# A change to a kernel

A Trainium2 kernel in raw Bass. Each change is traced through the code before it is run; then its result is given, and at the end why.

## The inputs

From the reference program:

~~~python
D_MODEL = 1024
BATCH = 1
SEQ = 512
DEPTH = 1
DEC_BATCH = 1
DEC_SEQ = 1024
PAST_LEN = 128
GRID_W = 64
N_Q_HEADS = 16
N_KV_HEADS = 4
HEAD_DIM = 64
Q_BLOCK = 128
ROPE_THETA = 10000.0
AXIS_DIM = HEAD_DIM // 2
Q_WIDTH = N_Q_HEADS * HEAD_DIM
KV_WIDTH = N_KV_HEADS * HEAD_DIM
SSM_WIDTH = 512
SSM_GROUP = 16
N_SSM_GROUPS = SSM_WIDTH // SSM_GROUP
SSM_STATE = 64
N_DIRECTIONS = 2
STEP_MIN = 1e-3
STEP_MAX = 1e-1
D_FF = 4 * D_MODEL
EPS = 1e-6
IN_WIDTH = Q_WIDTH + 2 * KV_WIDTH + SSM_WIDTH + 2 * D_MODEL
SPLIT_POINTS = (
    Q_WIDTH,
    Q_WIDTH + KV_WIDTH,
    Q_WIDTH + 2 * KV_WIDTH,
    Q_WIDTH + 2 * KV_WIDTH + SSM_WIDTH,
    Q_WIDTH + 2 * KV_WIDTH + SSM_WIDTH + D_MODEL,
)
kernel_name = "hybrid_gated_s5_axial_gqa_encoder"
_drawn_inputs = setup_inputs
def setup_inputs(seed: int = 0) -> dict:
    key = jax.random.key(seed)
    ks = jax.random.split(key, 24)
    f32 = jnp.float32
    def normal(k, shape, scale):
        return jax.random.normal(k, shape, f32) * scale
    n_idx = jnp.arange(SSM_STATE, dtype=f32)
    lam_shape = (DEPTH, N_DIRECTIONS, N_SSM_GROUPS, SSM_STATE)
    return {
        "x_prompt": jax.random.normal(ks[0], (BATCH, SEQ, D_MODEL), f32),
        "x_sample": jax.random.normal(ks[1], (DEC_BATCH, DEC_SEQ, D_MODEL), f32),
        "norm_mix": 1.0 + normal(ks[2], (DEPTH, D_MODEL), 0.02),
        "w_in": normal(ks[3], (DEPTH, D_MODEL, IN_WIDTH), D_MODEL ** -0.5),
        "q_norm": 1.0 + normal(ks[4], (DEPTH, HEAD_DIM), 0.02),
        "k_norm": 1.0 + normal(ks[5], (DEPTH, HEAD_DIM), 0.02),
        "w_attn_proj": normal(ks[6], (DEPTH, Q_WIDTH, D_MODEL), Q_WIDTH ** -0.5),
        "ssm_lambda_re": -0.5 + normal(ks[7], lam_shape, 0.01),
        "ssm_lambda_im": math.pi * n_idx + normal(ks[8], lam_shape, 0.01),
        "ssm_log_step": jax.random.uniform(ks[9], (DEPTH, N_DIRECTIONS, N_SSM_GROUPS), f32,
                                           math.log(STEP_MIN), math.log(STEP_MAX)),
        "ssm_b_re": normal(ks[10], (DEPTH, N_DIRECTIONS, N_SSM_GROUPS, SSM_STATE, SSM_GROUP), SSM_GROUP ** -0.5),
        "ssm_b_im": normal(ks[11], (DEPTH, N_DIRECTIONS, N_SSM_GROUPS, SSM_STATE, SSM_GROUP), SSM_GROUP ** -0.5),
        "ssm_c_re": normal(ks[12], (DEPTH, N_DIRECTIONS, N_SSM_GROUPS, SSM_GROUP, SSM_STATE), SSM_STATE ** -0.5),
        "ssm_c_im": normal(ks[13], (DEPTH, N_DIRECTIONS, N_SSM_GROUPS, SSM_GROUP, SSM_STATE), SSM_STATE ** -0.5),
        "ssm_d": normal(ks[14], (DEPTH, SSM_WIDTH), 1.0),
        "w_glu_a": normal(ks[15], (DEPTH, SSM_WIDTH, D_MODEL), SSM_WIDTH ** -0.5),
        "w_glu_b": normal(ks[16], (DEPTH, SSM_WIDTH, D_MODEL), SSM_WIDTH ** -0.5),
        "w_out": normal(ks[17], (DEPTH, D_MODEL, D_MODEL), D_MODEL ** -0.5),
        "norm_mlp": 1.0 + normal(ks[18], (DEPTH, D_MODEL), 0.02),
        "w_ff1": normal(ks[19], (DEPTH, D_MODEL, D_FF), D_MODEL ** -0.5),
        "w_ff2": normal(ks[20], (DEPTH, D_FF, D_MODEL), D_FF ** -0.5),
    }
def setup_inputs(seed=0):
    import zlib
    import numpy as np
    out = dict(_drawn_inputs(seed))
    spreads = {}
    factors = {'norm_mix': 8.0, 'q_norm': 8.0, 'k_norm': 8.0, 'ssm_lambda_re': 8.0, 'norm_mlp': 3.251}
    for name, (base, spread) in spreads.items():
        noise = np.random.default_rng([zlib.crc32(name.encode()), seed]).standard_normal(out[name].shape)
        drawn = base * np.exp(spread * noise) if base else spread * noise
        out[name] = __import__('jax').numpy.asarray(drawn.astype(out[name].dtype))
    for name, factor in factors.items():
        out[name] = (out[name] * factor).astype(out[name].dtype)
    return out
~~~

## The kernel

This version passes the check below. Parts that the changes do not touch are left out, as marked.

~~~python
import math
from contextlib import ExitStack
import numpy as np
import concourse.bass as bass
from concourse import mybir
ALU = mybir.AluOpType
ACT = mybir.ActivationFunctionType
AX = mybir.AxisListType
F32 = mybir.dt.float32
F32R = mybir.dt.float32r
P = 128
D_MODEL = 1024
D_FF = 4096
HEAD = 64
NQ, NKV = 16, 4
LEN_A, LEN_B = 512, 1024
TOK = LEN_A + LEN_B
BLK = 512
NBLK = TOK // BLK
KD = D_MODEL // P
# ... lines 21 to 24 left out
GROUPS, GC, STATE = 32, 16, 64
LN_EXP = "natural_log_exp_and_others"
Q_T, K_T, V_T, U_T, GA_T, GS_T = 0, 8, 10, 12, 16, 24
PROJ_T = 32
def f32(ap):
    return ap.bitcast(F32)
# ... lines 31 to 37 left out
QK_T = V_T
CH_A, CH_B = LEN_A // CHUNK, LEN_B // CHUNK
NCH = CH_A + CH_B
BATCH = 4
# ... lines 42 to 48 left out
        sem = lambda name: ctx.enter_context(nc.semaphore(name))
        self.u_v = [sem(f"stored_u_v{s}") for s in range(2)]
        self.gates = [sem(f"stored_gates{c}") for c in range(NBLK)]
        self.y = sem("stored_y")
        self.turn = sem("turn")
        self.attention = [sem(f"stored_attention{s}") for s in range(2)]
        self.stage = [ctx.enter_context(nc.sbuf_tensor(f"stage{s}", [P, TOK], F32)) for s in range(2)]
# ... lines 56 to 58 left out
        sb = lambda name, shape, dt=F32: ctx.enter_context(nc.sbuf_tensor(name, shape, dt))
        sem = lambda name: ctx.enter_context(nc.semaphore(name))
# ... lines 61 to 68 left out
        first, second = f32(self.k1[:, 0, LEN_A:TOK]), f32(block[2])
# ... lines 70 to 78 left out
        self.ones_set = sem("a_ones_set")
        self.max_mm = sem("a_max_mm")
        self.max_found = sem("a_max_found")
        self.y_ready = sem("s_y_ready")
# ... lines 83 to 112 left out
class Ahead:
    N_MIX = 6
    def __init__(self, nc, ctx, mid):
        sb = lambda name, shape, dt=F32: ctx.enter_context(nc.sbuf_tensor(name, shape, dt))
        sem = lambda name: ctx.enter_context(nc.semaphore(name))
        self.v = [sb(f"a_va{i}", [P, LEN_A // P, NKV, P], F32R) for i in range(2)]
        self.y_hi, self.y_lo = (t[:].rearrange("p k h d -> p k (h d)") for t in self.v)
        halves = lambda b: [b[:, i * KD * BLK:(i + 1) * KD * BLK].rearrange("p (k n) -> p k n", k=KD) for i in range(2)]
        self.a_hi, self.a_lo = halves(mid.block[0]), halves(mid.block[1])
        self.h_hi, self.h_lo = halves(mid.block[2])
# ... lines 123 to 128 stand in the diff
        self.mixlo_ready = sem("t_mixlo_ready")
        self.whi_ready = sem("t_whi_ready")
        self.wlo_ready = sem("t_wlo_ready")
# ... lines 132 to 135 left out
    def load_w(self, sp, w_tail, j):
        sp.dma_start(self.w_raw[j][:], w_tail[j]).then_inc(self.w_in_s[j], 16)
# ... lines 138 to 152 left out
def store_outputs(sp, mix_y, y, b_groups, done, chunk_toks=range(CHUNK)):
# ... lines 154 to 160 left out
        sb = lambda name, shape, dt=F32: ctx.enter_context(nc.sbuf_tensor(name, shape, dt))
        self.x_hi, self.x_lo, self.ident = mid.x_hi, mid.x_lo, mid.ident
        self.rs = sb("x_rs", [P, TOK])
        self.w_raw = [sb(f"w_raw{s}", [P, KD, P]) for s in range(2)]
        self.w_hi = [sb(f"w_hi{s}", [P, KD, P], F32R) for s in range(2)]
        self.w_lo = [sb(f"w_lo{s}", [P, KD, P], F32R) for s in range(2)]
# ... lines 167 to 182 left out
def project(nc, st, sh, x_t, w_in, gain, ones_d, qk_gain, head_mean_d, tables_d, lam_d, step_d, b_d, c_d, d_d,
            sign_d, ident_d, proj, roped):
    with ExitStack() as ctx:
        sb = lambda name, shape, dt=F32: ctx.enter_context(nc.sbuf_tensor(name, shape, dt))
        sem = lambda name: ctx.enter_context(nc.semaphore(name))
        x_hi, x_lo, rs, w_raw, w_hi, w_lo, stage = sh.x_hi, sh.x_lo, sh.rs, sh.w_raw, sh.w_hi, sh.w_lo, st.stage
        sq = sb("p1_sq", [P, 2, BLK])
# ... lines 190 to 219 left out
        acc = ctx.enter_context(nc.psum_tensor("p1_acc", [P, 6, BLK], F32))
# ... lines 221 to 225 left out
        w_in_s = [sem(f"p1_w_in{s}") for s in range(2)]
# ... lines 227 to 231 left out
        ln_done = sem("p1_ln_done")
# ... lines 233 to 235 left out
        whi_ready = sem("p1_whi_ready")
        wlo_ready = sem("p1_wlo_ready")
        summed = sem("p1_summed")
        evicted = sem("p1_evicted")
# ... lines 240 to 262 left out
        QK_PAIRS = QK_T // 2
        PAIRS_ = GA_T // 2
        NQK = NBLK * QK_T
        cols = lambda b: slice(b * BLK, (b + 1) * BLK)
        def all_pairs(eng, pair):
            pair(0, False, True)
            pair(1, True, True)
# ... lines 270 to 277 stand in the diff
        def means_due(i, r):
            if is_first(i):
                return (0, 1) if r == 5 else ()
            if isinstance(i, int) and i == 1 and r < 2:
                return (2 * r - 4, 2 * r - 3)
            return (r - MEAN_LAG,)
        ACT_SQ = 5
# ... lines 285 to 291 left out
        with nc.Block() as block:
            @block.sync
            def _(sp):
                def load_w(m, s):
                    sp.dma_start(w_raw[s][:], w_in[m]).then_inc(w_in_s[s], 16)
# ... lines 297 to 332 left out
                def pair(i, behind, own):
                    for r in range(6):
# ... lines 335 to 344 left out
                        if has(i, k, behind, own):
                            sp.wait_ge(lo_ready, 6 * i + (k + 1))
                            rows, tok = place(i, k)
# ... lines 348 to 354 stand in the diff
                for s in range(2):
                    sp.wait_ge(hi_out[s], 16 * (NQK // 2))
# ... lines 357 to 362 stand in the diff
                act.sem_inc(hln_done, 1)
                act.wait_ge(gain_in, 16)
                act.wait_ge(eps_set, 2)
                def high(s, count):
                    act.wait_ge(w_in_s[s], count)
                    act.activation(w_hi[s][:], w_raw[s][:], ACT.Copy).then_inc(whi_ready, 1)
                def split(b, k):
                    act.wait_ge(x_in[b][k // 2], 16 if b < 2 else 32)
                    act.activation(x_hi[b][:, k], x_tile(b, k), ACT.Identity,
                                   scale=g[:, k:k + 1]).then_inc(xhi_ready, 1)
# ... lines 373 to 400 left out
                def pair(i, behind, own):
                    first = is_first(i)
                    if behind and not own:
                        act.wait_ge(angle_ready, 1)
                        act.activation(mag[:], z[:, 0], ACT.Exp).then_inc(polar_ready, 1)
                        act.activation(sh.ratio[:], z[:, 0], ACT.Exp, scale=float(CHUNK)).then_inc(polar_ready, 1)
                        act.activation(unit[:, 0, 1], ang[:, 0], ACT.Sin).then_inc(polar_ready, 1)
# ... lines 408 to 414 stand in the diff
                            act.wait_ge(evicted, 6 * i + (6 + r + 1))
                            if not first or r >= 2:
                                act.wait_ge(hmean_ready, 6 * i + (r - 1))
                            act.activation(sq[:, r % 2], stage[r // 3][:, cols(r % 3)],
                                           ACT.Square).then_inc(hsq_ready, 1)
                        k = r - MEAN_LAG
                        if has(i, k, behind, own):
# ... lines 422 to 427 left out
                            act.activation(head_rs[:, k % 2], head_rs[:, k % 2], ACT.Exp,
                                           scale=-0.5).then_inc(hrs_ready, 1)
# ... lines 430 to 537 left out
            def _(dve):
# ... lines 539 to 592 left out
                def pair(i, behind, own, kinds=(0, 0)):
                    first = is_first(i)
                    for r in range(6):
# ... lines 596 to 601 left out
                        dve.tensor_tensor(stage[s][:, cols(b)], acc[:, r], rs[:, cols(b)],
                                          ALU.mult).then_inc(evicted, 1)
# ... lines 604 to 606 left out
                        if has(i, k, behind, own):
                            rope(i, k, kinds[int(k >= 0)])
                        if has(i, k - 1, behind, own):
# ... lines 610 to 616 stand in the diff
                    def link(ins):
                        n_link[0] += 1
# ... lines 619 to 637 left out
                pair(1, True, True)
                with dve.Fori(2, K_T // 2) as i:
# ... lines 640 to 646 stand in the diff
                def x_means(b):
                    if b == 0:
                        pe.wait_ge(ones_in, 16)
                    if b == 2:
                        pe.wait_ge(ln_done, 2)
# ... lines 652 to 689 left out
def gates_and_states(nc, st, sh, mid, ps, w_in, proj, mix, roped):
    with ExitStack() as ctx:
        sb = lambda name, shape, dt=F32: ctx.enter_context(nc.sbuf_tensor(name, shape, dt))
        sem = lambda name: ctx.enter_context(nc.semaphore(name))
        N = BATCH * NCH
        W = BATCH * 8 * GC
        R_OUT = 32 + GC
        w_raw, w_hi, w_lo = sh.w_raw, sh.w_hi, sh.w_lo
        gate = sb("s_gate", [P, 2, BLK])
# ... lines 699 to 722 left out
        S_BANK, Y_BANK, G_BANK = 0, 4, 6
# ... lines 724 to 739 left out
        y_done = sem("s_y_done")
        y_ready = mid.y_ready
        w_in_s = [sem(f"g_w_in{s}") for s in range(2)]
        whi_ready = sem("g_whi_ready")
        wlo_ready = sem("g_wlo_ready")
        summed = sem("g_summed")
        evicted = sem("g_evicted")
        stored = st.gates
        BATCHES = GROUPS // BATCH
# ... lines 749 to 751 left out
        class Batch:
            def __init__(self, i, o):
                self.i, self.o, self.par = i, o, o % 2
            def times(self, m, c):
                return self.o * m + c if self.i is None else self.i * (2 * m) + (self.o * m + c)
            def next(self):
                return Batch(self.i, self.o + 1)
# ... lines 759 to 766 left out
        with nc.Block() as block:
            @block.sync
            def _(sp):
# ... lines 770 to 776 left out
                                         ).then_inc(u_in[b.par], 16)
# ... lines 778 to 783 stand in the diff
                for s in range(2):
                    sp.wait_ge(st.u_v[s], 16 * (GA_T - QK_T) // 2)
                load_u(Batch(None, 0))
                def batch(b, first, last):
                    def store_gate(r):
# ... lines 789 to 803 stand in the diff
                                     resp[:, :, 7 - s:15 - s].rearrange("p g l c -> p g (l c)")
                                     ).then_inc(local_in, 16)
                    store_gate(3)
                    if not last:
                        sp.wait_ge(y_out, b.times(PER_U, 16))
# ... lines 809 to 824 left out
                mid.place_max(sp, 1, 1)
# ... lines 826 to 835 stand in the diff
                                   ps[:, Y_BANK:Y_BANK + 2, 0:2 * NCH].rearrange("p b (g k) -> p b g k", g=2),
                                   ACT.Gelu_apprx_tanh).then_inc(y_ready, 1)
                def decays(b):
                    act.wait_ge(in_ready, b.times(1, 1))
# ... lines 840 to 870 left out
                act.wait_ge(h_ready, BATCHES)
                act.activation(st.stage[0][:], sh.rs[:], ACT.Copy)
# ... lines 873 to 879 stand in the diff
                    n_link = [(0, 12, 18)[part]]
                    def link(ins):
                        n_link[0] += 1
                        ins.then_inc(g_done, 1)
                        pool.wait_ge(g_done, b.times(G_LINKS, n_link[0]))
                    if part == 0:
                        pool.wait_ge(par_ready, b.times(1, 1))
# ... lines 887 to 902 left out
                def batch(b, first, last):
                    def low(s):
                        pool.wait_ge(whi_ready, b.times(2, s + 3))
                        pool.tensor_tensor(w_lo[s][:], w_raw[s][:], f32(w_hi[s][:]),
                                           ALU.subtract).then_inc(wlo_ready, 1)
                    if not last:
                        low(0)
                        for part in range(3):
                            rotations(b.next(), part)
# ... lines 912 to 917 stand in the diff
            @block.vector
# ... lines 919 to 1022 left out
            def _(pe):
                pe.sem_inc(y_done, 1)
                flat = lambda t: t.rearrange("p l c -> p (l c)")
                def gate_tile(b, r):
                    s, c = divmod(r, NBLK)
                    if c == 0:
                        pe.wait_ge(whi_ready, b.times(2, s + 1))
                        pe.wait_ge(wlo_ready, b.times(2, s + 1))
                    pe.wait_ge(evicted, b.times(GB, r + 1))
                    for k in range(KD):
# ... lines 1033 to 1047 stand in the diff
                        outputs(Batch(b.i, b.o - 1))
                    pe.wait_ge(in_ready, b.times(1, 1))
                    for x in range(2):
                        for j in range(BATCH):
                            mm = pe.transpose(ps[:, S_BANK + x, j * P:(j + 1) * P], flat(in_t[x][:, j]), sh.ident[:])
                        mm.then_inc(t_done, 1)
# ... lines 1054 to 1057 left out
                    for j in range(BATCH):
                        for x in range(2):
                            mm = pe.matmul(ps[:, S_BANK + j, x * NCH:(x + 1) * NCH], in_w[:, x, j], u[b.par][:, j],
# ... lines 1061 to 1064 left out
                    for j in range(BATCH):
                        for x in range(2):
                            mm = pe.matmul(ps[0:R_OUT, Y_BANK, j * P:(j + 1) * P], bbar_b[:, x, j],
# ... lines 1068 to 1071 left out
                def first_max(u_):
                    pe.wait_ge(mid.q_in[u_], 48)
                    for j in range(4):
                        if u_ and j < 2:
                            pe.wait_ge(evicted, BATCHES * GB + 2)
                        elif u_:
                            pe.wait_ge(mid.max_found, 2 + j - 1)
                        pe.matmul(ps[:, first_bank(u_, j)], mid.max_query(u_, j), mid.k1[:, u_, 0:LEN_A],
                                  start=True, stop=True).then_inc(mid.max_mm, 1)
                all_batches(pe, batch)
# ... lines 1082 to 1089 stand in the diff
                    mid.turn_v(pe, ps[:, S_BANK + 2 + i], i)
QKP = 4
LAG = 3
def attention(nc, st, mid, fore, ps, roped, mix_y, mix, mix_t, w_tail):
    with ExitStack() as ctx:
        sb = lambda name, shape, dt=F32: ctx.enter_context(nc.sbuf_tensor(name, shape, dt))
        sem = lambda name: ctx.enter_context(nc.semaphore(name))
        k1, k2, q1, q2, nmax = mid.k1, mid.k2, mid.q1, mid.q2, mid.nmax
        v1, v2 = ([fore.v[i], sb(f"a_v{i + 1}", [P, LEN_B // P, NKV, P], F32R)] for i in range(2))
# ... lines 1099 to 1106 stand in the diff
        v_turned = mid.v_turned
        q_in, nmax_in, max_mm, max_found = mid.q_in, mid.nmax_in, mid.max_mm, mid.max_found
        stored = st.attention
        v1_ready = sem("a_v1_ready")
        v2_ready = sem("a_v2_ready")
        scored = sem("a_scored")
        exp_done = sem("a_exp_done")
# ... lines 1114 to 1122 stand in the diff
                self.v1, self.v2 = v1[v], v2[v]
        A = Seq(0, 0, LEN_A // P, 4, 0, 0, 0)
        B = Seq(16, 16 * A.n, LEN_B // P, 8, LEN_A // P, 1, 1)
        SEQS = (A, B)
# ... lines 1127 to 1132 left out
        LN_STEP, RDEN_STEP, SCALE_STEP = LAG, LAG + 1, LAG + 2
# ... lines 1134 to 1140 left out
        def wait_plo(eng, quad, s, back):
            if s == 1:
                eng.wait_ge(plo_dve, quad + (1 if back else 2))
# ... lines 1144 to 1150 stand in the diff
            c, half = divmod(i, 2)
            return t[min(c, 1)][:, max(4 * c - 4, 0):max(4 * c - 4, 0) + 4, 2 * half:2 * half + 2, 0:HEAD]
# ... lines 1153 to 1156 left out
        def left_over(sq, off):
            return range(off // sq.n, -1, -1)
# ... lines 1159 to 1162 left out
        with nc.Block() as block:
            @block.sync
            def _(sp):
                def store(u, kv, head, blk):
                    sp.wait_ge(normed, u + 3)
                    sp.dma_start(mix[head][:, bass.ds(blk * BLK, BLK)], o[kv % 2][:]).then_inc(stored[kv % 2], 16)
# ... lines 1169 to 1189 left out
                for sq in SEQS:
                    n_blk = sq.iters // 4
                    for bi in range(n_blk):
# ... lines 1193 to 1216 left out
                        if sq is A:
                            iteration(1, False, False)
                            iteration(2, False, False)
                        else:
# ... lines 1221 to 1230 stand in the diff
                def four_steps(i):
                    for s, phi_done, n in ((0, phi_dve, 1), (2, phi_dve, 2), (3, phi_act, 2)):
                        pool.wait_ge(phi_done, 2 * i + n)
                        pool.wait_ge(pv_done, QKP * i + (s + 1))
                        pool.tensor_tensor(p_lo[s][:], p32[s][:], f32(p_hi[s][:]),
                                           ALU.subtract).then_inc(plo_pool, 1)
# ... lines 1237 to 1240 left out
                for n in range(4):
                    four_steps(FIRST_B + 6 + n)
                    part = slice(2 * n, 2 * n + 2)
                    low = pool.tensor_tensor(fore.w_lo[0][:, part], fore.w_raw[0][:, part],
                                             f32(fore.w_hi[0][:, part]), ALU.subtract)
                low.then_inc(fore.wlo_ready, 1)
                with pool.Fori(FIRST_B + 10, FOURS) as i:
# ... lines 1248 to 1255 stand in the diff
                def ln_sums(u, s):
                    act.wait_ge(normed, u + 1)
                    act.activation(den[s][:], ps[HEAD:P, O_BANK + s], ACT.Ln).then_inc(ln_done, 1)
                def exp_sums(u, s):
                    act.wait_ge(ln_done, u + 1)
                    act.activation(den[s][:], den[s][:], ACT.Exp, scale=-1.0).then_inc(rden_done, 1)
                for i in range(2):
                    split_v(i)
                for sq in SEQS:
                    def iteration(it, last):
                        for kv in range(NKV):
                            for kt in range(sq.n):
# ... lines 1268 to 1270 left out
                                act.activation(p32[kt % QKP][:], ps[:, ST_BANK + kt % 2], ACT.Exp,
                                               scale=HEAD ** -0.5).then_inc(exp_done, 1)
# ... lines 1273 to 1291 left out
                                if d:
                                    act.wait_ge(pv_done, step + (1 + QKP - LAG))
                                    ln_sums(it * 4 + (sq.u0 + kv - d), (kv + d) % 2)
                                d = due(sq, RDEN_STEP, it, kv, kt)
                                if d:
# ... lines 1297 to 1303 stand in the diff
                        exp_sums(last_unit - d, (1 + d) % 2)
            @block.vector
            def _(dve):
                dve.sem_inc(normed, 2)
                dve.sem_inc(plo_dve, 1)
                def find_max(sq, u, s, j):
# ... lines 1310 to 1314 left out
                    dve.tensor_reduce(nmax[s][:, j:j + 1], src, AX.X if sq is A else AX.XY, ALU.max,
                                      negate=True).then_inc(max_found, 1)
                def low_v(i):
                    dve.wait_ge(v1_ready, i + 1)
                    dve.tensor_tensor(v_place(v2, i), v_from(i), f32(v_place(v1, i)),
# ... lines 1320 to 1326 stand in the diff
                    dve.wait_ge(stored[s], half)
                    dve.tensor_tensor(o[s][:], ps[0:HEAD, O_BANK + s], den[s][:],
                                      ALU.mult).then_inc(normed, 1)
                for sq in SEQS:
                    def iteration(it, last):
                        for kv in range(NKV):
                            for kt in range(sq.n):
# ... lines 1334 to 1350 left out
                                if d:
                                    scale_out(it * 4 + (sq.u0 + kv - d), (kv + d) % 2)
                                ahead = next_seq(sq, last, kv)
                                if ahead:
                                    per = sq.n // 4
# ... lines 1356 to 1362 stand in the diff
                pe.sem_inc(pv_done, QKP)
                def max_part(sq, u, s, kt):
# ... lines 1365 to 1370 left out
                    mm = pe.matmul(ps[:, bank], mid.max_query(s, j),
# ... lines 1372 to 1374 left out
                def output(sq, unit, s, kt, step, quad):
                    wait_plo(pe, quad, kt % QKP, False)
                    if kt == 0:
                        pe.wait_ge(normed, unit + 1)
                    out = ps[:, O_BANK + s % 2]
                    first, last = kt == 0, kt == sq.n - 1
                    pe.matmul(out, sq.v1[:, kt, s], p_hi[kt % QKP][:], start=first, stop=False)
                    pe.matmul(out, sq.v2[:, kt, s], p_hi[kt % QKP][:], start=False, stop=False)
                    pe.matmul(out, sq.v1[:, kt, s], p_lo[kt % QKP][:], start=False,
# ... lines 1384 to 1391 stand in the diff
                            ahead, s_ahead = unit + 2, (kv + 2) % 4
                            sq_ahead = next_seq(sq, last, kv)
                            n_of = lambda k: it + (sq.u0 // 4 + 1 + (1 if k >= NKV else 0))
                            pe.wait_ge(nmax_in[kv], n_of(kv) * 16)
                            pe.wait_ge(q_in[kv], n_of(kv) * 48)
                            if sq_ahead is not sq and sq_ahead:
                                pe.wait_ge(k_first_in[1], 32 * NKV)
                            if sq_ahead:
                                pe.wait_ge(q_in[s_ahead], n_of(kv + 2) * 48)
                            for kt in range(sq.n):
                                step = it * (4 * sq.n) + (sq.s0 + kv * sq.n + kt)
                                tile = sq.kt0 + kt
                                pe.wait_ge(exp_done, step + 1)
# ... lines 1405 to 1407 left out
                                pe.matmul(out, k2[0:HEAD + 1, kv, keys], q2[kv][0:HEAD + 1], start=False,
                                          stop=True).then_inc(scored, 1)
# ... lines 1410 to 1416 stand in the diff
                                    for part in range(sq_ahead.n // sq.n):
                                        max_part(sq_ahead, ahead, s_ahead, kt * (sq_ahead.n // sq.n) + part)
                                i = v_part(V_TURN, sq, it, kv, kt)
                                if i is not None:
# ... lines 1421 to 1429 left out
                    for kt in range(sq.n - LAG, sq.n):
                        output(sq, sq.u0 + 4 * sq.iters - 1, 3, kt, sq.s0 + (4 * sq.iters - 1) * sq.n + kt,
                               four(sq, sq.iters - 1, 3, kt))
# ... lines 1433 to 1439 stand in the diff
        h_hi, h_lo, y_hi, y_lo, a_hi, a_lo = fore.h_hi, fore.h_lo, fore.y_hi, fore.y_lo, fore.a_hi, fore.a_lo
        x1 = sb("t_x1", [P, KD, BLK])
        w_raw = fore.w_raw
        w_hi = fore.w_hi + [sb("t_whi1", [P, KD, P], F32R)]
        w_lo = fore.w_lo + [sb("t_wlo1", [P, KD, P], F32R)]
# ... lines 1445 to 1450 left out
        rs = sb("t_rs", [P, BLK])
# ... lines 1452 to 1459 stand in the diff
        w_in_s, mixhi_ready, mixlo_ready = fore.w_in_s, fore.mixhi_ready, fore.mixlo_ready
        whi_ready, wlo_ready = fore.whi_ready, fore.wlo_ready
# ... lines 1462 to 1469 left out
        merge_step = sem("t_merge_step")
# ... lines 1471 to 1473 left out
        x1_ready = sem("t_x1_ready")
# ... lines 1475 to 1477 left out
        sq_step = sem("t_sq_step")
        mean_done = sem("t_mean_done")
        ln_done = sem("t_ln_done")
# ... lines 1481 to 1485 left out
        alo_ready = sem("t_alo_ready")
        f2_added = sem("t_f2_added")
# ... lines 1488 to 1491 left out
        N_MIX, chunk = fore.N_MIX, fore.chunk
# ... lines 1493 to 1498 left out
        gates = proj[GA_T:GS_T + KD].rearrange("(t m) p n -> m p t n", t=2)
        with nc.Block() as block:
            @block.sync
            def _(sp):
                def load_w(j, s):
                    sp.dma_start(w_raw[s][:], w_tail[j]).then_inc(w_in_s[s], 16)
                def next_w(b, j, s):
                    sp.wait_ge(wlo_ready, b * TAIL_T + j + 3)
                    load_w(j + 2, s)
                sp.sem_inc(y_out, 16)
                for c in range(NBLK):
                    sp.wait_ge(st.gates[c], 16 * (2 * KD) + 16)
                for s in range(2):
# ... lines 1512 to 1517 stand in the diff
                        sp.wait_ge(sg_ready, b * KD + 1)
                    else:
                        sp.wait_ge(mixlo_ready, b * N_MIX + c - 1)
# ... lines 1521 to 1571 left out
            def _(pool):
                def low(i, s):
                    pool.wait_ge(whi_ready, 2 * i + (s + 1))
                    pool.wait_ge(w_in_s[s], 16 * i + 16)
                    pool.tensor_tensor(w_lo[s][:], w_raw[s][:], f32(w_hi[s][:]),
                                       ALU.subtract).then_inc(wlo_ready, 1)
                low(0, 1)
                with pool.Fori(1, NBLK * TAIL_T // 2 + 1) as i:
                    for s in range(2):
# ... lines 1581 to 1587 stand in the diff
                def w_high(b, j, s):
                    act.wait_ge(w_in_s[s], b * (8 * TAIL_T) + (j - s) * 8 + 16)
                    act.wait_ge(summed, b * TAIL_T + j + 1)
                    act.activation(w_hi[s][:], w_raw[s][:], ACT.Copy).then_inc(whi_ready, 1)
# ... lines 1592 to 1597 left out
                def one_block(b, more_blocks):
# ... lines 1599 to 1625 left out
                    for kind, q, j0 in SECT:
# ... lines 1627 to 1652 left out
                        elif more_blocks and (kind, q) in PREFETCH:
                            for i in range(PAIRS):
                                pair(i)
                                c = PREFETCH[kind, q] + i
                                if c < N_MIX:
                                    act.wait_ge(summed, b * TAIL_T + H_FREE + 2)
                                    act.wait_ge(mix_in[c % 2], b * 48 + (c // 2 + 1) * 16)
                                    act.activation(chunk(c)[1], g_raw[c % 2][:], ACT.Copy).then_inc(mixhi_ready, 1)
                        else:
                            with act.Fori(0, PAIRS) as i:
                                pair(i)
# ... lines 1664 to 1673 stand in the diff
                    _, hi, lo = chunk(c)
                    dve.wait_ge(mixhi_ready, b * N_MIX + c + 1)
                    dve.tensor_tensor(lo, src, f32(hi), ALU.subtract).then_inc(mixlo_ready, 1)
# ... lines 1677 to 1682 stand in the diff
                    with dve.Fori(0, KD // 2) as i:
                        for s in range(2):
                            mm = b * KD + 2 * i + s
# ... lines 1686 to 1688 left out
                            dve.wait_ge(mhi_ready, mm + 1)
# ... lines 1690 to 1755 left out
            def _(pe):
# ... lines 1757 to 1760 left out
                def product(bank, s, x_hi, x_lo, k0=0, n=KD, each=None, done=True):
                    for k in range(n):
                        if each:
                            each(k)
                        mm = three_products(pe, ps[:, bank], w_hi[s][:, k0 + k], w_lo[s][:, k0 + k],
                                            x_hi[:, k], x_lo[:, k], k == 0, k == n - 1)
                    if done:
                        mm.then_inc(summed, 1)
# ... lines 1769 to 1772 left out
                def one_block(b, more_blocks):
                    with pe.Fori(0, KD // 2) as i:
                        for s in range(2):
                            pe.wait_ge(mixlo_ready, b * N_MIX + 2)
                            pe.wait_ge(f2_added, b * (4 * KD) + 2)
                            m = b * KD + 2 * i + s
                            pe.wait_ge(merge_step, m * 3 + 3)
# ... lines 1780 to 1788 stand in the diff
                            pe.wait_ge(x1_ready, b * KD + 2 * i + (s + 1))
                            product(O_BANK + s, s, a_hi[0], a_lo[0], each=(
                                lambda k: pe.wait_ge(mlo_ready, b * KD + k + 2))
                                if first and s == 0 else None)
# ... lines 1793 to 1816 left out
def encoder_layer(nc, ap, y_t):
    scratch = lambda name, shape: nc.dram_tensor(name, shape, F32).ap()
    proj = scratch("proj_scratch", [PROJ_T, P, TOK])
    roped = scratch("roped_scratch", [2, NQ + NKV, HEAD, TOK])
    mix = scratch("mix_scratch", [12, P, TOK])
    with ExitStack() as sems:
        st = Stores(nc, sems)
        mids = sems.enter_context(ExitStack())
        bank_use = sems.enter_context(ExitStack())
        mid = Middle(nc, mids, st)
        with ExitStack() as ctx:
            sh = Shared(nc, ctx, mid)
            project(nc, st, sh, ap["x_t"], ap["w_in_t"], ap["norm_mix_t"], ap["model_mean"], ap["qk_gain"],
                    ap["head_mean"], ap["rope"], ap["lam"], ap["log_step"], ap["ssm_b"], ap["ssm_c"],
                    ap["ssm_d_t"], ap["direction"], ap["identity"], proj, roped)
            banks = bank_use.enter_context(nc.psum_tensor("banks", [P, 8, BLK], F32))
            gates_and_states(nc, st, sh, mid, banks, ap["w_in_t"], proj, mix, roped)
# ... lines 1834 to 1841 stand in the diff
def tail_stream(w_attn, w_glu_a, w_glu_b, w_out, w_ff1, w_ff2):
# ... lines 1843 to 1893 left out
    y_t = nc.dram_tensor("y_t", (NBLK, P, KD, BLK), F32, kind="ExternalOutput").ap()
# ... lines 1895 to 1902 left out
~~~

## The check

Each version is built for the chip and then run in the instruction-level simulator with its race detector on. The run must end, and the outputs must be finite and agree with the reference within bounds. A version can fail by a data race, a semaphore race, a deadlock, NaN or inf, wrong values, a read of memory that it has not written, or a refusal by the build. The simulator fills memory that was never written with NaN and refuses most reads of bytes that still belong to an earlier tile.

## Change 1, to the kernel above

~~~diff
--- before.py
+++ after.py
@@ -123,6 +123,10 @@
         self.w_raw = [sb(f"t_wraw{s}", [P, KD, P]) for s in range(2)]
         self.w_hi = [sb("t_whi0", [P, KD, P], F32R)]
         self.w_lo = [sb("t_wlo0", [P, KD, P], F32R)]
+        self.den = [sb(f"a_den{s}", [HEAD, BLK]) for s in range(2)]
+        self.ln_done = sem("a_ln_done")
+        self.rden_done = sem("a_rden_done")
+        self.normed = sem("a_normed")
         self.w_in_s = [sem(f"t_w_in{s}") for s in range(2)]
         self.first_in = sem("t_first_in")
         self.mixhi_ready = sem("t_mixhi_ready")
@@ -270,8 +274,10 @@
             with eng.Fori(2, QK_PAIRS) as i:
                 pair(i, True, True)
             pair(QK_PAIRS, True, False)
-            with eng.Fori(QK_PAIRS + 1, PAIRS_) as i:
+            for i in range(QK_PAIRS + 1, PAIRS_):
                 pair(i, False, False)
+        def is_last(i):
+            return isinstance(i, int) and i == PAIRS_ - 1
         def is_first(i):
             return isinstance(i, int) and i == 0
         MEAN_LAG, ROPE_LAG, LO_LAG = 2, 3, 4
@@ -348,7 +354,7 @@
                             sp.dma_start(rows_of(1)[rows, tok], f32(r_lo[:, k % 2])).then_inc(lo_out[k % 2], 16)
                     if behind and not own:
                         sp.dma_start(bb_in, b_d).then_inc(b_in, 16)
-                    for s in range(2) if not own else ():
+                    for s in range(1 if is_last(i) else 2) if not own else ():
                         sp.wait_ge(evicted, 6 * i + (6 + 3 * s + 3))
                         sp.dma_start(proj[2 * i + s], stage[s][:]).then_inc(stored[s], 16)
                 all_pairs(sp, pair)
@@ -357,6 +363,7 @@
                     sp.wait_ge(lo_out[s], 16 * (NQK // 2))
                 sp.wait_ge(b_in, 16)
                 sp.wait_ge(cc_in, 16)
+                sp.wait_ge(w_in_s[1], 16 * (PAIRS_ + 1))
             @block.scalar
             def _(act):
                 act.preload_act_table_set(LN_EXP)
@@ -408,7 +415,7 @@
                         act.activation(unit[:, 0, 0], ang[:, 1], ACT.Sin, scale=-1.0,
                                        bias=half_pi[:, 0:1]).then_inc(polar_ready, 1)
                     for r in range(6):
-                        if r in (2, 5):
+                        if r == 2 or r == 5 and not is_last(i):
                             act.wait_ge(summed, 6 * i + (r + 1))
                             high(r // NBLK, 16 * i + 32)
                         if has(i, r, behind, own):
@@ -610,7 +617,7 @@
                             low_half(i, k - 1)
                         if has(i, k, behind, own):
                             rope_sum(i, k)
-                        if b == 2 and not (first and r == 2):
+                        if b == 2 and not (first and r == 2) and not (is_last(i) and r == 5):
                             low(s, 2 * i + (s + 3))
                 def angles():
                     n_link = [0]
@@ -640,7 +647,7 @@
                     pair(i, True, True)
                 pair(K_T // 2, True, True, (0, 1))
                 pair(QK_PAIRS, True, False, (1, 1))
-                with dve.Fori(QK_PAIRS + 1, PAIRS_) as i:
+                for i in range(QK_PAIRS + 1, PAIRS_):
                     pair(i, False, False)
             @block.tensor
             def _(pe):
@@ -778,6 +785,7 @@
                 def store_y(b):
                     sp.wait_ge(y_ready, b.times(1, 2))
                     store_outputs(sp, y_dst, u[b.par], group_slice(b), y_out)
+                sp.dma_start(proj[GA_T - 1], st.stage[1][:]).then_inc(st.u_v[1], 16)
                 sp.sem_inc(y_out, 16)
                 for c in range(NBLK):
                     sp.sem_inc(stored[c], 16)
@@ -789,15 +797,20 @@
                         sp.wait_ge(evicted, b.times(GB, r + 3))
                         sp.dma_start(proj[b.times(2, GA_T + r // NBLK)][:, cols(r % NBLK)],
                                      gate[:, r % 2]).then_inc(stored[r % NBLK], 16)
+                    def load_w(s):
+                        sp.wait_ge(wlo_ready, b.times(2, s + 1))
+                        sp.dma_start(w_raw[s][:], w_in[b.times(2, GA_T + 2 + s)]).then_inc(w_in_s[s], 16)
                     if not last:
-                        for s in range(2):
-                            sp.wait_ge(wlo_ready, b.times(2, s + 1))
-                            sp.dma_start(w_raw[s][:], w_in[b.times(2, GA_T + 2 + s)]).then_inc(w_in_s[s], 16)
+                        load_w(0)
+                        if not first:
+                            load_w(1)
                     store_gate(0)
                     if not first:
                         store_y(Batch(b.i, b.o - 1))
                     store_gate(1)
                     store_gate(2)
+                    if first:
+                        load_w(1)
                     sp.wait_ge(resp_ready, b.times(1, 1))
                     for s in range(CHUNK):
                         sp.dma_start(local[s * GC:(s + 1) * GC],
@@ -826,10 +839,11 @@
                 mid.load_v(sp, proj, 1, slice(LEN_A, TOK))
             @block.scalar
             def _(act):
+                act.sem_inc(evicted, 2)
+                act.sem_inc(whi_ready, 1)
+                act.sem_inc(y_ready, 1)
                 act.preload_act_table(ACT.Gelu_apprx_tanh)
-                act.sem_inc(whi_ready, 2)
-                act.sem_inc(evicted, 2)
-                act.sem_inc(y_ready, 1)
+                act.activation(w_hi[1][:], w_raw[1][:], ACT.Copy).then_inc(whi_ready, 1)
                 def gelu(b):
                     act.wait_ge(y_done, b.times(1, 2))
                     act.activation(u[b.par].rearrange("p (b g) k -> p b g k", b=2),
@@ -873,7 +887,7 @@
                 gelu(Batch(None, BATCHES - 1))
             @block.gpsimd
             def _(pool):
-                pool.sem_inc(wlo_ready, 2)
+                pool.sem_inc(wlo_ready, 1)
                 POWERS = (16, 32, 64)
                 G_LINKS = 6 * len(POWERS) + 1
                 def rotations(b, part):
@@ -912,6 +926,8 @@
                         low(1)
                 for part in range(3):
                     rotations(Batch(None, 0), part)
+                pool.wait_ge(whi_ready, 2)
+                pool.tensor_tensor(w_lo[1][:], w_raw[1][:], f32(w_hi[1][:]), ALU.subtract).then_inc(wlo_ready, 1)
                 all_batches(pool, batch)
                 pool.wait_ge(summed, BATCHES * GB - 1)
                 pool.memset(f32(mid.k2[HEAD:HEAD + 1]), 1.0).then_inc(mid.ones_set, 1)
@@ -1033,15 +1049,16 @@
                         mm = three_products(pe, ps[:, G_BANK + r % 2], w_hi[s][:, k], w_lo[s][:, k],
                                             sh.x_hi[c][:, k], sh.x_lo[c][:, k], k == 0, k == KD - 1)
                     mm.then_inc(summed, 1)
-                def outputs(b):
+                def outputs(b, groups_=range(BATCH)):
                     pe.wait_ge(local_in, b.times(16 * CHUNK, 16 * CHUNK))
                     pe.wait_ge(h_ready, b.times(1, 1))
-                    for j in range(BATCH):
+                    for j in groups_:
                         out = ps[:, Y_BANK + j // 2, (j % 2) * NCH:(j % 2 + 1) * NCH]
                         pe.matmul(out, local[:, j], u[b.par][:, j], start=True, stop=False)
                         pe.matmul(out, flat(out_w[:, 0, j]), groups(gin[0])[:, j], start=False, stop=False)
                         mm = pe.matmul(out, flat(out_w[:, 1, j]), groups(gin[1])[:, j], start=False, stop=True)
-                    mm.then_inc(y_done, 1)
+                    if j == BATCH - 1:
+                        mm.then_inc(y_done, 1)
                 def batch(b, first, last):
                     gate_tile(b, 0)
                     if not first:
@@ -1082,8 +1099,9 @@
                 pe.wait_ge(mid.k_first_in[0], 32)
                 pe.wait_ge(resp_ready, BATCHES)
                 first_max(0)
+                outputs(Batch(None, BATCHES - 1), range(BATCH // 2))
                 first_max(1)
-                outputs(Batch(None, BATCHES - 1))
+                outputs(Batch(None, BATCHES - 1), range(BATCH // 2, BATCH))
                 pe.wait_ge(mid.v_in, 32)
                 pe.wait_ge(mid.max_found, 2 + 4)
                 for i in range(2):
@@ -1099,8 +1117,7 @@
         p32 = [sb(f"a_p32{s}", [P, BLK]) for s in range(QKP)]
         p_hi = [sb(f"a_phi{s}", [P, BLK], F32R) for s in range(QKP)]
         p_lo = [sb(f"a_plo{s}", [P, BLK], F32R) for s in range(QKP)]
-        den = [sb(f"a_den{s}", [HEAD, BLK]) for s in range(2)]
-        o = st.o
+        den, o = fore.den, st.o
         ST_BANK, O_BANK, MX_BANK = 0, 2, 4
         V_BANK = (O_BANK, O_BANK + 1, MX_BANK, MX_BANK + 1, MX_BANK, MX_BANK + 1)
         k_first_in, k_in, ones_set = mid.k_first_in, mid.k_in, mid.ones_set
@@ -1114,9 +1131,7 @@
         phi_dve, phi_act = sem("a_phi_dve"), sem("a_phi_act")
         plo_dve, plo_pool = sem("a_plo_dve"), sem("a_plo_pool")
         pv_done = sem("a_pv_done")
-        ln_done = sem("a_ln_done")
-        rden_done = sem("a_rden_done")
-        normed = sem("a_normed")
+        ln_done, rden_done, normed = fore.ln_done, fore.rden_done, fore.normed
         class Seq:
             def __init__(self, u0, s0, n, iters, kt0, blk0, v):
                 self.u0, self.s0, self.n, self.iters, self.kt0, self.blk0 = u0, s0, n, iters, kt0, blk0
@@ -1144,7 +1159,7 @@
             else:
                 eng.wait_ge(plo_pool, 3 * quad + ((0, None, 1, 2)[s] + (1 if back else 4)))
         V_TURN = {(1, 2): 2, (1, 3): 3, (2, 2): 4, (2, 3): 5}
-        V_SPLIT = {(1, 3): 2, (2, 0): 3, (2, 3): 4, (3, 0): 5}
+        V_SPLIT = {(1, 2): 2, (1, 3): 3, (2, 2): 4, (2, 3): 5}
         def v_part(table, sq, it, kv, kt):
             return table.get((kv, kt)) if sq is A and isinstance(it, int) and it == 0 else None
         def v_place(t, i):
@@ -1221,10 +1236,14 @@
                             with sp.Fori(1, 3) as g:
                                 iteration(g, False, False)
                         iteration(3, False, True)
-                    store(sq.u0 + 4 * sq.iters - 1, NKV - 1, NQ - 1, sq.blk0 + n_blk - 1)
+                    if sq is A:
+                        store(sq.u0 + 4 * sq.iters - 1, NKV - 1, NQ - 1, sq.blk0 + n_blk - 1)
             @block.gpsimd
             def _(pool):
-                for t, value in ((v1[0], 1.0), (v2[0], 0.0), (v1[1], 1.0)):
+                for t, value in ((v1[0], 1.0), (v2[0], 0.0), (v1[1], 1.0), (v2[1], 0.0)):
+                    if t is v2[1]:
+                        for c in range(NBLK):
+                            pool.wait_ge(st.gates[c], 16 * (2 * KD) + 16)
                     pool.memset(f32(t[:, :, :, HEAD:P]), value).then_inc(ones_set, 1)
                 pool.sem_inc(plo_pool, 3)
                 pool.sem_inc(fore.wlo_ready, 2)
@@ -1248,8 +1267,8 @@
                     four_steps(i)
             @block.scalar
             def _(act):
+                act.sem_inc(exp_done, 2)
                 act.preload_act_table_set(LN_EXP)
-                act.sem_inc(exp_done, 2)
                 def split_v(i):
                     act.wait_ge(v_turned, i + 1)
                     act.activation(v_place(v1, i), v_from(i), ACT.Copy).then_inc(v1_ready, 1)
@@ -1297,7 +1316,7 @@
                                     exp_sums(it * 4 + (sq.u0 + kv - d), (kv + d) % 2)
                     for_iterations(act, sq, iteration)
                     last_unit = sq.u0 + 4 * sq.iters - 1
-                    for d in left_over(sq, RDEN_STEP):
+                    for d in left_over(sq, RDEN_STEP) if sq is A else ():
                         if d in left_over(sq, LN_STEP):
                             act.wait_ge(pv_done, sq.s0 + 4 * sq.iters * sq.n + QKP)
                             ln_sums(last_unit - d, (1 + d) % 2)
@@ -1320,7 +1339,6 @@
                                       ALU.subtract).then_inc(v2_ready, 1)
                 for i in range(2):
                     low_v(i)
-                dve.memset(f32(v2[1][:, :, :, HEAD:P]), 0.0).then_inc(ones_set, 1)
                 def scale_out(u, s):
                     dve.wait_ge(rden_done, u + 1)
                     half = (u - s) * 8
@@ -1356,7 +1374,7 @@
                                     if kt % per == per - 1:
                                         find_max(ahead, it * 4 + (sq.u0 + kv + 2), (kv + 2) % 4, kt // per)
                     for_iterations(dve, sq, iteration)
-                    for d in left_over(sq, SCALE_STEP):
+                    for d in left_over(sq, SCALE_STEP) if sq is A else ():
                         scale_out(sq.u0 + 4 * sq.iters - 1 - d, (1 + d) % 2)
             @block.tensor
             def _(pe):
@@ -1384,8 +1402,7 @@
                               stop=last).then_inc(pv_done, 1)
                 for n, sq in enumerate(SEQS):
                     pe.wait_ge(k_in[n], (16, 32 + 16 * NKV)[n])
-                    if sq is A:
-                        pe.wait_ge(ones_set, 1)
+                    pe.wait_ge(ones_set, (1, 5)[n])
                     def iteration(it, last):
                         for kv in range(NKV):
                             unit = it * 4 + (sq.u0 + kv)
@@ -1410,7 +1427,7 @@
                                 if sq is A and isinstance(it, int) and it == 0:
                                     if kv == 0 and kt == LAG:
                                         pe.wait_ge(v2_ready, 2)
-                                        pe.wait_ge(ones_set, 5)
+                                        pe.wait_ge(ones_set, 3)
                                     if kv >= 2 and kt < 2:
                                         pe.wait_ge(v2_ready, 2 * kv - 1 + kt)
                                 if sq_ahead:
@@ -1433,7 +1450,7 @@
 TAIL_T = 2 * KD + KD + 2 * (D_FF // P)
 QUART = 8
 MLP_ORDER = [("f1", 0), ("f1", 1), ("f2", 0), ("f1", 2), ("f2", 1), ("f1", 3), ("f2", 2), ("f2", 3)]
-def tail(nc, st, fore, mix, proj, x_t, w_tail, gain, ones_d, y_t):
+def tail(nc, st, fore, ps, mix, proj, x_t, w_tail, gain, ones_d, y_t):
     with ExitStack() as ctx:
         sb = lambda name, shape, dt=F32: ctx.enter_context(nc.sbuf_tensor(name, shape, dt))
         sem = lambda name: ctx.enter_context(nc.semaphore(name))
@@ -1452,8 +1469,8 @@
         gn = sb("t_gain", [P, KD])
         eps = sb("t_eps", [P, 1])
         ones = sb("t_ones", [P, P])
-        ps = ctx.enter_context(nc.psum_tensor("t_ps", [P, 8, BLK], F32))
-        A_BANK, G_BANK, O_BANK, F1_BANK, F2_BANK, MEAN = 0, 2, 6, 0, 2, 4
+        A_BANK, G_BANK, O_BANK, F1_BANK, F2_BANK, MEAN = 0, 4, 2, 0, 2, 4
+        LAST_BANK, LAST_UNIT, s_last = 3, NBLK * NQ - 1, 1
         const_in = sem("t_const_in")
         eps_set = sem("t_eps_set")
         act_turn = sp_turn = st.turn
@@ -1512,6 +1529,9 @@
                     sp.dma_start(g_raw[s][:], gates[s][:, :, 0:BLK]).then_inc(g_in[s], 16)
                 sp.dma_start(gn[:], gain).then_inc(const_in, 16)
                 sp.dma_start(ones[:], ones_d).then_inc(const_in, 16)
+                sp.wait_ge(fore.normed, LAST_UNIT + 3)
+                sp.dma_start(mix[0:8].rearrange("t p n -> (t p) n")[D_MODEL - HEAD:D_MODEL, TOK - BLK:TOK],
+                             st.o[s_last][:]).then_inc(st.attention[s_last], 16)
                 def mix_chunk(b, c):
                     s, blk = c % 2, bass.ds(b * BLK, BLK)
                     if c < 2:
@@ -1581,7 +1601,10 @@
                         low(i, s)
             @block.scalar
             def _(act):
-                act.preload_act_table(ACT.Sigmoid)
+                act.activation(fore.den[s_last][:], ps[HEAD:P, LAST_BANK], ACT.Ln).then_inc(fore.ln_done, 1)
+                act.wait_ge(fore.ln_done, LAST_UNIT + 1)
+                act.activation(fore.den[s_last][:], fore.den[s_last][:], ACT.Exp,
+                               scale=-1.0).then_inc(fore.rden_done, 1)
                 act.sem_inc(relu_ready, 2)
                 for sem_ in (sg_ready, mhi_ready, ahi_ready):
                     act.sem_inc(sem_, 1)
@@ -1664,10 +1687,11 @@
                 all_blocks(act, one_block)
             @block.vector
             def _(dve):
+                dve.sem_inc(f2_added, 2)
+                dve.sem_inc(merge_step, 6)
                 dve.memset(eps[:], EPS).then_inc(eps_set, 1)
-                for s_ in (x1_ready, alo_ready, f2_added, sq_step):
+                for s_ in (x1_ready, alo_ready, sq_step):
                     dve.sem_inc(s_, 2)
-                dve.sem_inc(merge_step, 6)
                 for s_ in (merged32, mlo_ready, tsq_ready):
                     dve.sem_inc(s_, 1)
                 def mix_low(b, c, src):
@@ -1677,6 +1701,11 @@
                 for c in range(2, N_MIX):
                     for k in range(2):
                         fore.low(dve, c, k)
+                    if c == 2:
+                        dve.wait_ge(fore.rden_done, LAST_UNIT + 1)
+                        dve.wait_ge(st.attention[s_last], 16 * (NBLK * NQ // 2 - 1))
+                        dve.tensor_tensor(st.o[s_last][:], ps[0:HEAD, LAST_BANK], fore.den[s_last][:],
+                                          ALU.mult).then_inc(fore.normed, 1)
                 dve.wait_ge(const_in, 32)
                 def one_block(b, more_blocks):
                     x_rs = st.stage[0][:, bass.ds(b * BLK, BLK)]
@@ -1780,9 +1809,9 @@
                             weights(b, 4 * i + 2 * s)
                             product(G_BANK + 2 * s, 0, y_hi, y_lo, 0, 4, done=False)
                             product(G_BANK + 2 * s + 1, 0, y_hi, y_lo, 4, 4)
-                            pe.wait_ge(mixlo_ready, b * N_MIX + N_MIX)
                             weights(b, 4 * i + (2 * s + 1))
-                            product(A_BANK + s, 1, h_hi, h_lo)
+                            product(A_BANK + s, 1, h_hi, h_lo, each=(
+                                lambda k: pe.wait_ge(mixlo_ready, b * N_MIX + k // 2 + 3)))
                     def out_pair(i, first=False):
                         for s in range(2):
                             weights(b, 2 * i + (S2 + s))
@@ -1834,8 +1863,7 @@
         fore = Ahead(nc, mids, mid)
         attention(nc, st, mid, fore, banks, roped, by_channel(mix[8:12]),
                   mix[0:8].rearrange("t p n -> (t p) n").rearrange("(h d) n -> h d n", d=HEAD), mix, ap["w_tail_t"])
-        bank_use.close()
-        tail(nc, st, fore, mix, proj, ap["x_t"], ap["w_tail_t"], ap["norm_mlp_t"], ap["model_mean"], y_t)
+        tail(nc, st, fore, banks, mix, proj, ap["x_t"], ap["w_tail_t"], ap["norm_mlp_t"], ap["model_mean"], y_t)
 def tiles(w):
     k, m = w.shape
     return w.reshape(k // P, P, m // P, P).transpose(2, 1, 0, 3)
~~~

### Trace

1. The diff, in order.
   - `Ahead` gains `den` (2 x 2048 B per partition) and three semaphores.
   - In `project`, pairs 6 and 7 are unrolled. The last pair drops its second store, high half and low half. `sp` gains a wait on `w_in_s[1]`.
   - In `gates_and_states`, `sp` stores `stage[1]`, and `load_w(1)` moves in the first batch. ACT makes `w_hi[1]` and Pool makes `w_lo[1]`.
   - `outputs` can be issued in halves around `first_max(1)`.
   - In `attention`, `V_SPLIT` moves earlier, the `v2[1]` memset moves to Pool, the `ones_set` waits become 3 and 5, and the last unit of B is not finished.
   - In `tail`, that unit is finished from bank 3, `G_BANK` is 4, `O_BANK` is 2, the `mixlo_ready` wait is per k, and `banks` is passed in.

2. Is the skipped store of project made exactly once? `PAIRS_` is 16 // 2 = 8. Pair 7 with s = 1 is `proj[15]`, and the new store writes `proj[GA_T - 1]`, also 15. `st.u_v[1]` counts pairs 5 and 6 in `project` (32) and then the new store (48). The wait is 16 * 6 // 2 = 48 and precedes `load_u`. The printed gates code writes `st.stage[0]` late, and `load_u` comes behind that wait, so the source is not disturbed. This place closes.

3. Does the weight tile still arrive? Pair 7 formerly waited for 16*7 + 32 = 144 on `w_in_s[1]`. The new wait is 16*(8+1) = 144. The raw tile is therefore present before ACT reads it in the next block, which already takes `w_hi` and `w_lo` over from `project` under plain `sem_inc` lines.

4. Counts in gates. `whi_ready` goes 1 by `sem_inc`, then 2 by the Copy. Pool waits 2, and `wlo_ready` goes from 1 to 2. `gate_tile` waits 1 and 1 for s = 0, then 2 and 2 for s = 1. `load_w(0)` needs 1. `load_w(1)` needs 2, after both readers of `w_raw[1]`. In a middle batch o = 3, `load_w(1)` waits 2*3 + 2 = 8, and low halves up to batch 2 give 8. The first `load_w(1)` follows `store_gate(2)`, which needs `evicted` 5, hence gate tiles 0 to 2. Those use s = 0 only, so no cycle appears.

5. Split outputs. j = 0, 1 write bank 4 and j = 2, 3 write bank 5. `y_done` rises only at j = 3. Matmuls finish in program order by the Trainium skill's tensor engine page, so one increment covers both halves. `resp_ready` at `BATCHES` stands before `first_max(0)`, so the response in bank 4 has been read. The early half needs `h_ready` and `local_in`, neither of which visibly depends on `first_max(1)`. The vector order there is left out.

6. `ones_set` in attention. It enters at 1 from the `k2` memset. Pool adds 2, 3, 4 and 5 for `v1[0]`, `v2[0]`, `v1[1]`, `v2[1]`, in queue order. The first A output waits 3 and uses only `v1[0]` and `v2[0]`. B waits 5, which covers the rest. DVE's value writes use columns 0 to 63, disjoint from columns 64 to 127.

7. Moved addresses. Moving `den` ahead of `v1[1]` shifts the later attention tiles up by 4096 B. Could `v2[1]` land on `s_gate`, still being stored? Pool waits `16 * (2 * KD) + 16` = 272 on each `st.gates[c]`, that is 16 stores and the initial 16. The memset is closed. `v1[1]`, `p32`, `p_hi` and `p_lo[1]` have no such wait; they stay within the span the old attention covered, but whose writer covers which byte rests on omitted allocations. This remains an open risk.

8. `V_SPLIT`. Turn 2 is at (1,2), and the split and low half now sit at the same step. Can they block the turn? The PE issues scores of that step, then `max_part`, then the turn into bank 4. ACT waits `v_turned`, then DVE waits `v1_ready`. DVE's `find_max` is printed at the end of a step, so `low_v` sits earlier. If the turn waited for the maximum of kt = 2 there would be a cycle. If bank 4 held the maximum of kt = 0, the wait was met two steps before. The bank of `max_part` and the turn's waits are left out. The reuse waits `kt < 2` with 3 + kt at kv = 2 fit banks 4 and 5 belonging to kt 0 and 1, with turns at kt 2 and 3, which gives no cycle. This is evidence rather than proof.

9. Last unit. `left_over(B, ...)` for offsets 3, 4 and 5 with n = 8 gives d = 0 only, so exactly unit 47 is deferred, with slot 1 and bank 2 + 1 = 3. `LAST_UNIT` is 3*16 - 1 = 47. `ln_done` reaches 48, `rden_done` 48, `normed` 2 + 48 = 50, and `sp` waits 47 + 3 = 50. The reuse wait on `o[1]` is 16*23 = 368, the same as (47 - 1)*8. The destination is rows 960 to 1023 and the last 512 columns: head 15, block 2. For A, both left-over units are still finished and stored.

10. Does anyone block that finish? ACT issues Ln and Exp first. DVE does `fore.low` for c = 2, whose raw data comes from the attention prefetch, then scales. `sp` waits for `normed` before its mix chunks. Nothing printed in DVE's path needs those chunks. `den` is written by Ln before Exp and read after `rden_done`.

11. Tail banks. In the first block G writes 4 to 7 and A writes 0 and 1, so neither touches bank 3 while ACT and DVE read it. O writes 2 and 3 only after `mlo_ready`, which follows DVE's scaling. F2 also uses 2 and 3: F1 needs all of x1, whose increments follow the reads of O. In the next block `f2_added` >= 32b + 2 stands at the start. MEAN at 4 follows merges that have read G, as the output product needs every merged tile.

12. `mixlo_ready` per k: k = 0 waits 3 and k = 7 waits 6 = `N_MIX`. Chunks 0 and 1 are the two y chunks, and chunks 2 to 5 hold two h tiles each. The counts agree in every block.

13. The tail holds 4096 B more for `den`; its whole sum cannot be formed. The Sigmoid preload ahead of the new Ln and Exp is removed; `one_block` still preloads Sigmoid.

14. Every count that can be formed agrees. The riskiest new access is the tail's read of bank 3 beside the re-based banks, closed by `dve.wait_ge(fore.rden_done, LAST_UNIT + 1)` and the `mlo_ready` chain before O. The residual doubts are the same-step split, a possible deadlock, and shifted addresses, a possible race. The forecast is a pass.

Verdict before the run: it passes the check (chance of passing: 69 in 100).

### Result

The version passed the check. It also gave the right result on a Trainium2 chip.

## Why change 1 passed

A near version failed with a data race:

~~~text
RaceCondition: Single-core race (core 0)
WRITE(a_v2) without proper synchronization with prior op READ(s_gate) that updates stored_gates2 to 272, but this WRITE only waited on stored_gates2 >= 256. The prior op is SDMA packets on HWDGE queue of SP (qSPDynamicHW) engines 0,1,2,3,4,5,6,7,8,9,10,11,12,13,14,15 (#491 on engine 0).
Prior Instruction I-3416 :  SP DMACopy wait:S[g_evicted]>=50 out=[dt.float32@proj_scratch_set+6095872:[[1536, 128], [1, 512]]] in=[dt.float32@s_gate_set+512:[[1024, 128], [1, 512]]] queue=qSPDynamicHW mode=Copy oob_is_err=True cce_op=AluOpType.bypass single_packet=False ant_dge_precooked=True  update:S[stored_gates2]+=16
[cut]
~~~

From that version to this one:

~~~diff
--- before.py
+++ after.py
@@ -1242,4 +1242,7 @@
             def _(pool):
                 for t, value in ((v1[0], 1.0), (v2[0], 0.0), (v1[1], 1.0), (v2[1], 0.0)):
+                    if t is v2[1]:
+                        for c in range(NBLK):
+                            pool.wait_ge(st.gates[c], 16 * (2 * KD) + 16)
                     pool.memset(f32(t[:, :, :, HEAD:P]), value).then_inc(ones_set, 1)
                 pool.sem_inc(plo_pool, 3)
~~~

The easiest place to break was the new Pool memset of `v2[1]`, columns `HEAD:P`, at the start of `attention`. Those bytes overlap `s_gate`, the gate buffer of the previous function, which `sp` stores to `proj` by DMA. The near version had the same four-tile loop on Pool without a wait. Its message pairs `WRITE(a_v2)` with `READ(s_gate)` of I-3416, an SP DMA that raises `stored_gates2` to 272, while the write had only waited for 256. So the last store of that column block could still be reading when the memset wrote.

The added lines, `pool.wait_ge(st.gates[c], 16 * (2 * KD) + 16)` for each `c`, close this. Each semaphore starts at 16 and takes 16 stores of 16, so 16 * 16 + 16 = 272 is reached only when every store has landed. The DMA page of the Trainium skill gives the rule: only the full completion count says that a DMA is done.

The other waits fit: PE waits for `ones_set` 3 before the first A output, when `v1[0]` and `v2[0]` are filled, and for 5 before B.

The trace in hindsight. The forecast was right. Step 7 decided it: it named `v2[1]` against `s_gate`, counted 272 and found the wait, which is exactly the near version's race. Step 10 says "Nothing printed in DVE's path needs those chunks"; before the scaling DVE waits only for `mixhi_ready` of c = 2, `fore.rden_done` and `st.attention[s_last]`, so that claim holds. Steps 5 and 8 rested on left-out vector and turn lines, step 7 on unprinted allocations, and step 13 on a sum not formed. The pass settles the build and the simulated schedule for these doubts.

To carry over. When a memset or other first write of a tile moves to another engine and the tile reuses bytes of an earlier function's buffer, check that the new engine is ordered after the completion of the last DMA that reads those bytes; its own wait for the full completion count does that.
